# A change to a kernel

A Trainium2 kernel in Tile. Each change is traced through the code before it is run; then its result is given, and at the end why.

## The inputs

From the reference program:

~~~python
D_MODEL = 1024
BATCH = 1
SEQ = 256
DEPTH = 2
N_MIXERS = 2
CONV_WIDTH = D_MODEL
CONV_K = 3
N_HEADS = 16
HEAD_DIM = D_MODEL // N_HEADS
ATTN_WIDTH = N_HEADS * HEAD_DIM
MOBA_BLOCK = 256
MOBA_TOPK = 3
Q_CHUNK = 64
N_CONV_LAYERS = (DEPTH + 1) // 2
N_ATTN_LAYERS = DEPTH // 2
EPS = 1e-6
NEG = -1e30
kernel_name = "hybrid_shortconv_moba_gated"
_drawn_inputs = setup_inputs
def setup_inputs(seed: int = 0) -> dict:
    key = jax.random.key(seed)
    ks = jax.random.split(key, 10)
    f32 = jnp.float32
    x = jax.random.normal(ks[0], (BATCH, SEQ, D_MODEL), f32)
    norm_g = 1.0 + 0.02 * jax.random.normal(ks[1], (DEPTH, D_MODEL), f32)
    conv_w_in = jax.random.normal(ks[2], (N_CONV_LAYERS, D_MODEL, 4 * CONV_WIDTH), f32) * D_MODEL ** -0.5
    conv_w = jax.random.normal(ks[3], (N_CONV_LAYERS, CONV_K, CONV_WIDTH), f32) * CONV_K ** -0.5
    conv_w_out = jax.random.normal(ks[4], (N_CONV_LAYERS, CONV_WIDTH, D_MODEL), f32) * CONV_WIDTH ** -0.5
    attn_w_in = jax.random.normal(ks[5], (N_ATTN_LAYERS, D_MODEL, 4 * ATTN_WIDTH), f32) * D_MODEL ** -0.5
    q_norm_g = 1.0 + 0.02 * jax.random.normal(ks[6], (N_ATTN_LAYERS, HEAD_DIM), f32)
    k_norm_g = 1.0 + 0.02 * jax.random.normal(ks[7], (N_ATTN_LAYERS, HEAD_DIM), f32)
    attn_w_out = jax.random.normal(ks[8], (N_ATTN_LAYERS, ATTN_WIDTH, D_MODEL), f32) * ATTN_WIDTH ** -0.5
    return {"x": x, "norm_g": norm_g, "conv_w_in": conv_w_in, "conv_w": conv_w,
            "conv_w_out": conv_w_out, "attn_w_in": attn_w_in, "q_norm_g": q_norm_g,
            "k_norm_g": k_norm_g, "attn_w_out": attn_w_out}
def setup_inputs(seed=0):
    import zlib
    import numpy as np
    out = dict(_drawn_inputs(seed))
    spreads = {}
    factors = {'q_norm_g': 8.0, 'k_norm_g': 8.0}
    for name, (base, spread) in spreads.items():
        noise = np.random.default_rng([zlib.crc32(name.encode()), seed]).standard_normal(out[name].shape)
        drawn = base * np.exp(spread * noise) if base else spread * noise
        out[name] = __import__('jax').numpy.asarray(drawn.astype(out[name].dtype))
    for name, factor in factors.items():
        out[name] = (out[name] * factor).astype(out[name].dtype)
    return out
~~~

## The kernel

This version passes the check below.

~~~python
from contextlib import ExitStack
import concourse.bass as bass
import concourse.tile as tile
from concourse import mybir
from concourse._compat import with_exitstack
from concourse.masks import make_identity
F32 = mybir.dt.float32
F32R = mybir.dt.float32r
AF = mybir.ActivationFunctionType
ALU = mybir.AluOpType
AX = mybir.AxisListType
P = 128
S = 256
DM = 1024
KT = DM // P
NH = 16
HD = 64
NPAIR = NH // 2
EPS = 1e-6
MASKED = -1e30 * 2.0**8
BLOCKS = (
    [("ci", 1024, "K"), ("ci", 2048, "F"), ("ci", 0, "F"), ("ci", 3072, "F")]
    + [("ci", 1536, "F"), ("ci", 2560, "F"), ("ci", 512, "F"), ("ci", 3584, "F")]
    + [("co", 0, "K"), ("co", 512, "F")]
    + [("ai", 1024, "K"), ("ai", 0, "K"), ("ai", 2048, "K")]
    + [("ai", 1536, "K"), ("ai", 512, "K"), ("ai", 2560, "K")]
    + [("ai", 3072, "F"), ("ai", 3584, "F")]
    + [("ao", 0, "K"), ("ao", 512, "F")]
)
NU = 80
AHEAD = 3
WARM = 8
@with_exitstack
def hybrid_kernel(
    ctx: ExitStack,
    tc: tile.TileContext,
    xT: bass.AP,
    w: bass.AP,
    small: bass.AP,
    out: bass.AP,
):
    nc = tc.nc
    pe, dve, act, pool = nc.tensor, nc.vector, nc.scalar, nc.gpsimd
    one = ctx.enter_context(tc.tile_pool(name="one", bufs=1))
    rawp = ctx.enter_context(tc.tile_pool(name="rawp", bufs=4))
    wp = ctx.enter_context(tc.tile_pool(name="wp", bufs=AHEAD + 2))
    tp = ctx.enter_context(tc.tile_pool(name="tp", bufs=2))
    psm = ctx.enter_context(tc.tile_pool(name="psm", bufs=8, space=bass.MemoryType.PSUM))
    def bank_m():
        return psm.tile([P, 512], F32, tag="mm", name="mm")
    def bank_a():
        return bank_m()
    act.preload_act_table(AF.Silu)
    sm = one.tile([P, 42], F32, name="sm")
    x_sb = one.tile([P, KT, S], F32, tag="xsz", name="x_sb")
    ident = one.tile([P, P], F32, name="ident")
    ones = one.tile([P, 2], F32, name="ones")
    nhalf = one.tile([P, 8], F32, name="nhalf")
    dist = one.tile([P, S], F32, name="dist")
    g0, g1, taps = sm[:, 0:8], sm[:, 8:16], sm[:, 16:40]
    zero = one.tile([P, 512], mybir.dt.bfloat16, tag="rb", name="zero")
    dve.memset(zero, 0.0)
    idle = psm.tile([P, 512], F32, tag="mm", name="mm")
    for _ in range(WARM):
        pe.matmul(idle, lhsT=zero[:, 0:P], rhs=zero, start=True, stop=True)
    raws, his, los = {}, {}, {}
    def load(g):
        if 2 * g >= NU or g in raws:
            return
        raws[g] = rawp.tile([P, 2, 1024], F32, name="raw")
        if g < 3:
            return
        nc.sync.dma_start(raws[g], w[2 * g : 2 * g + 2].rearrange("u p e -> p u e"))
    def split(u, parts=1):
        if u >= NU or u in his:
            return
        raw = raws[u // 2][:, u % 2, :]
        his[u] = wp.tile([P, 1024], F32R, name="whi")
        los[u] = wp.tile([P, 1024], F32R, name="wlo")
        n = 1024 // parts
        for i in range(parts):
            c = slice(i * n, (i + 1) * n)
            act.copy(his[u][:, c], raw[:, c])
            dve.tensor_sub(los[u][:, c], raw[:, c], his[u][:, c].bitcast(F32))
        if u % 2 == 1:
            load(u // 2 + 4)
    def three(o, wh, wl, x, start, stop):
        pe.matmul(o, lhsT=wh, rhs=x, start=start, stop=stop, skip_group_check=True)
        pe.matmul(o[:, 0:S], lhsT=wl, rhs=x[:, 0, :], start=False, stop=stop, skip_group_check=True)
    def add_halves(o, ps):
        low = tp.tile([P, S], F32, name="low")
        act.copy(low, ps[:, S:512])
        dve.tensor_add(o, ps[:, 0:S], low)
    load(0)
    w0v = raws[0].rearrange("p u (k f) -> p (u k) f", f=512)
    w0s = w[0:2].rearrange("u p (k f) -> p u k f", f=512)
    nc.sync.dma_start(w0v[:, 0, 0:S], w0s[:, 0, 0, 0:S])
    nc.sync.dma_start(x_sb[:, 0, :], xT[:, 0, :])
    pool.dma_start(sm, small)
    nc.sync.dma_start(w0v[:, 0, S:512], w0s[:, 0, 0, S:512])
    for k in range(1, 4):
        nc.sync.dma_start(x_sb[:, k, :], xT[:, k, :])
        nc.sync.dma_start(w0v[:, k, :], w0s[:, k // 2, k % 2, :])
    load(1)
    for i in range(2):
        nc.sync.dma_start(x_sb[:, 4 + 2 * i : 6 + 2 * i, :], xT[:, 4 + 2 * i : 6 + 2 * i, :])
        nc.sync.dma_start(raws[1][:, i, :], w[2 + i])
    load(2)
    for i in range(2):
        nc.sync.dma_start(raws[2][:, i, :], w[4 + i])
    for g in range(3, 4):
        load(g)
    dve.memset(ones, 1.0)
    dve.memset(nhalf, -0.5)
    xs = one.tile([P, KT, 2, S], F32R, name="xs")
    ys = one.tile([P, KT, 2, S], F32R, name="ys")
    ssum = one.tile([P, S], F32, name="ssum")
    def split_x(k):
        act.activation(xs[:, k, 0], x_sb[:, k], AF.Copy, scale=g0[:, k : k + 1])
        dve.scalar_tensor_tensor(
            xs[:, k, 1], x_sb[:, k], g0[:, k : k + 1], xs[:, k, 0].bitcast(F32), op0=ALU.mult, op1=ALU.subtract
        )
    def sumsq(src, k):
        if k == 0:
            pool.tensor_mul(ssum, src, src)
        else:
            sq = tp.tile([P, S], F32, name="sq", bufs=3)
            if k < 5:
                pool.tensor_mul(sq, src, src)
            else:
                act.activation(sq, src, AF.Square)
            pool.tensor_add(ssum, ssum, sq)
    def norm_stats(name, bank):
        v = one.tile([P, 2], F32, name=f"v{name}")
        r = one.tile([P, 2], F32, name=f"r{name}")
        rb = one.tile([P, S], F32, tag="rb", name=f"rb{name}")
        ps = bank()
        for t in range(2):
            pe.matmul(ps[:, 2 * t : 2 * t + 2], lhsT=ssum[:, t * P : (t + 1) * P], rhs=ones, start=True, stop=True)
        dve.tensor_scalar(v, ps[:, 0:4:2], 1.0 / DM, EPS, op0=ALU.mult, op1=ALU.add)
        pool.tensor_tensor(r, v, nhalf[:, 0:2], op=ALU.pow)
        return v, r, rb
    def norm_bcast(r, rb, bank):
        ps = bank()
        for t in range(2):
            pe.matmul(
                ps[:, t * P : (t + 1) * P], lhsT=r[:, t : t + 1].to_broadcast([P, P]), rhs=ident, start=True, stop=True
            )
        act.copy(rb, ps[:, 0:S])
    NT1 = 4
    c2t = one.tile([P, NT1, S], F32, tag="vh", name="c2")
    cvt = one.tile([P, NT1, S], F32, tag="vl", name="cv")
    c2 = [c2t[:, i] for i in range(NT1)]
    cv = [cvt[:, i] for i in range(NT1)]
    up = [one.tile([P, S + 2], F32, name=f"up_{i}") for i in range(2)]
    for i in range(2):
        dve.memset(up[i][:, 0:2], 0.0)
    st = {}
    def ev_c(j, ps):
        add_halves(c2[j % NT1], ps)
        pool.tensor_mul(c2[j % NT1], c2[j % NT1], st["r2"])
    def ev_x(j, ps):
        u, c = up[j % 2], cv[j % NT1]
        add_halves(u[:, 2 : S + 2], ps)
        pool.tensor_mul(u[:, 2 : S + 2], u[:, 2 : S + 2], c2[j % NT1])
        act.activation(c, u[:, 0:S], AF.Copy, scale=taps[:, j : j + 1])
        for i in (1, 2):
            dve.scalar_tensor_tensor(
                c, u[:, i : i + S], taps[:, 8 * i + j : 8 * i + j + 1], c, op0=ALU.mult, op1=ALU.add
            )
    def ev_b(j, ps):
        b = tp.tile([P, S], F32, tag="z", name="b")
        add_halves(b, ps)
        pool.tensor_mul(cv[j % NT1], b, cv[j % NT1])
    def split_y(j, y):
        act.copy(ys[:, j, 0], y)
        dve.tensor_sub(ys[:, j, 1], y, ys[:, j, 0].bitcast(F32))
    def ev_z(j, ps):
        z = tp.tile([P, S], F32, name="z")
        add_halves(z, ps)
        pool.tensor_mul(z, z, st["rb"])
        s = tp.tile([P, S], F32, name="s")
        act.activation(s, z, AF.Silu)
        pool.tensor_mul(s, s, st["rb"])
        y = tp.tile([P, S], F32, name="y")
        pool.tensor_mul(y, s, cv[j % NT1])
        split_y(j, y)
    def mm_f(u, x, joined=False):
        ps = bank_m()
        wh = his[u].rearrange("p (k f) -> p k f", f=P)
        wl = los[u].rearrange("p (k f) -> p k f", f=P)
        for k in range(KT):
            if not joined:
                three(ps, wh[:, k], wl[:, k], x[:, k], k == 0, k == KT - 1)
                continue
            for i, (a, b) in enumerate(((wh, 0), (wh, 1), (wl, 0))):
                last = k == KT - 1 and i == 2
                pe.matmul(ps[:, 0:S], lhsT=a[:, k], rhs=x[:, k, b], start=(k == 0 and i == 0), stop=last)
        return ps
    def mm_k(u, kp, banks, x, ks=(0, 1)):
        wh = his[u].rearrange("p (k f) -> p k f", f=512)
        wl = los[u].rearrange("p (k f) -> p k f", f=512)
        for kk in ks:
            k = 2 * kp + kk
            for f in range(4):
                c = slice(f * P, (f + 1) * P)
                three(banks[f], wh[:, kk, c], wl[:, kk, c], x[:, k], k == 0, k == KT - 1)
    def mm_t(u, kp, banks, x):
        wh = his[u].rearrange("p (k f) -> p k f", f=512)
        wl = los[u].rearrange("p (k f) -> p k f", f=512)
        for kk in range(2):
            k = 2 * kp + kk
            for t in range(2):
                c = slice(t * P, (t + 1) * P)
                o, a, b = banks[t], x[:, k, 0, c], x[:, k, 1, c]
                pe.matmul(o, lhsT=a, rhs=wh[:, kk], start=(k == 0), stop=False)
                pe.matmul(o, lhsT=a, rhs=wl[:, kk], start=False, stop=False)
                pe.matmul(o, lhsT=b, rhs=wh[:, kk], start=False, stop=(k == KT - 1))
    h1 = one.tile([P, KT, S], F32, name="h1")
    gg = one.tile([P, 1], F32, name="gg")
    epsv = one.tile([P, 2], F32, name="epsv")
    def ev_h1(j, ps):
        dve.tensor_add(h1[:, j], ps[:, 0:S], x_sb[:, j])
        dve.tensor_add(h1[:, j], ps[:, S:512], h1[:, j])
        act.activation(xs[:, j, 0], h1[:, j], AF.Copy, scale=g1[:, j : j + 1])
        dve.scalar_tensor_tensor(
            xs[:, j, 1], h1[:, j], g1[:, j : j + 1], xs[:, j, 0].bitcast(F32), op0=ALU.mult, op1=ALU.subtract
        )
        sumsq(h1[:, j], j)
    def ev_gate(j, ps):
        z = tp.tile([P, S], F32, name="z")
        add_halves(z, ps)
        pool.tensor_mul(z, z, st["rb"])
        s = tp.tile([P, S], F32, name="s")
        act.activation(s, z, AF.Silu)
        y = tp.tile([P, S], F32, name="y")
        dve.tensor_mul(y, s, st["av"][:, j])
        split_y(j, y)
    kn = {}
    def ev_qk(name, t, ps):
        sq = tp.tile([P, 512], F32, name="sqk")
        act.activation(sq, ps, AF.Square)
        ss = tp.tile([P, 8], F32, name="ss")
        dve.tensor_reduce(ss, sq.rearrange("p (h d) -> p h d", d=HD), axis=AX.X, op=ALU.add)
        dve.tensor_scalar(ss, ss, 1.0 / HD, epsv[:, t : t + 1], op0=ALU.mult, op1=ALU.add)
        rk = tp.tile([P, 8], F32, name="rk")
        pool.tensor_tensor(rk, ss, nhalf, op=ALU.pow)
        n = tp.tile([P, 512], F32, name="kn")
        dve.tensor_mul(
            n.rearrange("p (h d) -> p h d", d=HD),
            ps.rearrange("p (h d) -> p h d", d=HD),
            rk[:, :, None].to_broadcast([P, 8, HD]),
        )
        kn[name, t] = n
    def tr_qk(name, half, t):
        n = kn.pop((name, t))
        ps = bank_a()
        for i in range(4):
            pe.transpose(ps[:, i * P : (i + 1) * P], n[:, i * P : (i + 1) * P], ident)
        psv = ps.rearrange("p (j t) -> p j t", t=P)
        ts = slice(t * P, (t + 1) * P)
        if t == 0:
            st[name, half] = one.tile([P, 2, 4, S], F32R, tag=f"{name}T", name=f"{name}T")
            if name == "k":
                st["kl", half] = one.tile([P, 4, S], F32R, tag="kl", name="kl")
        both = st[name, half]
        for s in range(2):
            r, r2 = slice(s * HD, s * HD + HD), slice(HD - s * HD, P - s * HD)
            hi = both[r, s, :, ts]
            if name == "k":
                act.activation(hi, psv[r], AF.Copy, scale=gg[r])
                dve.scalar_tensor_tensor(
                    st["kl", half][r, :, ts], psv[r], gg[r], hi.bitcast(F32), op0=ALU.mult, op1=ALU.subtract
                )
                pool.tensor_copy(both[r2, s, :, ts], hi.bitcast(F32))
            else:
                act.copy(hi, psv[r])
                dve.tensor_sub(both[r2, s, :, ts], psv[r], hi.bitcast(F32))
    def ev_v(half, t, ps):
        if t == 0:
            st["vh", half] = one.tile([P, 2, 512], F32R, tag="vh", name="vh")
            st["vl", half] = one.tile([P, 2, 512], F32R, tag="vl", name="vl")
        vh, vl = st["vh", half], st["vl", half]
        act.activation(vh[:, t], ps, AF.Copy, scale=st["r"][:, t : t + 1])
        dve.scalar_tensor_tensor(
            vl[:, t], ps, st["r"][:, t : t + 1], vh[:, t].bitcast(F32), op0=ALU.mult, op1=ALU.subtract
        )
    biases, probs, pts = {}, {}, {}
    def make_bias(j):
        b = tp.tile([P, 2, S], F32, name="bias", bufs=3)
        for s in range(2):
            slope = 2.0 ** (-8.0 * (2 * j + s + 1) / NH)
            pool.tensor_scalar(b[:, s], dist, slope, 1.0, op0=ALU.mult, op1=ALU.mult)
        biases[j] = b
    def att_s(j):
        sc = [bank_a(), bank_a()]
        half, jj = j // 4, j % 4
        k, q, kl = st["k", half], st["q", half], st["kl", half]
        for q0, k1, c0 in ((0, P, 0), (P, S, P)):
            for s in range(2):
                o = sc[s][:, c0 : c0 + k1]
                pe.matmul(o, lhsT=q[:, s, jj, q0 : q0 + P], rhs=k[:, s, jj, 0:k1], start=True, stop=False)
            for s in range(2):
                r = slice(s * HD, s * HD + HD)
                o = sc[s][:, c0 : c0 + k1]
                pe.matmul(o, lhsT=q[r, s, jj, q0 : q0 + P], rhs=kl[r, jj, 0:k1], start=False, stop=True)
        b = biases.pop(j)
        sums = tp.tile([P, 4], F32, name="sums")
        rs = tp.tile([P, 4], F32, name="rs")
        nm = tp.tile([P, 4], F32, name="nm")
        pr = []
        for s in range(2):
            neg = tp.tile([P, 384], F32, name="neg")
            p = tp.tile([P, 384], F32, name="prob", bufs=4)
            for t, (c, bc) in enumerate(((slice(0, P), slice(P, S)), (slice(P, 384), slice(0, S)))):
                i = 2 * s + t
                dve.tensor_tensor_reduce(
                    out=neg[:, c], in0=sc[s][:, c], in1=b[:, s, bc], scale=-1.0, scalar=3.0e38,
                    op0=ALU.add, op1=ALU.min, accum_out=nm[:, i : i + 1],
                )
                act.activation(
                    p[:, c], neg[:, c], AF.Exp, bias=nm[:, i : i + 1], scale=-1.0, accum_out=sums[:, i : i + 1]
                )
            pr.append(p)
        dve.reciprocal(rs, sums)
        for s in range(2):
            for t, c in enumerate((slice(0, P), slice(P, 384))):
                i = 2 * s + t
                dve.tensor_scalar(pr[s][:, c], pr[s][:, c], rs[:, i : i + 1], None, op0=ALU.mult)
        probs[j] = pr
        if j + 2 < NPAIR:
            make_bias(j + 2)
    def att_t(j):
        pr = probs.pop(j)
        ph = tp.tile([P, 2, 384], F32R, name="ph")
        pl = tp.tile([P, 2, 384], F32R, name="pl")
        for s in range(2):
            ps = bank_a()
            for i in range(3):
                c = slice(i * P, (i + 1) * P)
                pe.transpose(ps[:, c], pr[s][:, c], ident)
            act.copy(ph[:, s], ps[:, 0:384])
            dve.tensor_sub(pl[:, s], ps[:, 0:384], ph[:, s].bitcast(F32))
        pts[j] = ph, pl
    def att_v(j):
        ph, pl = pts.pop(j)
        ps = bank_a()
        o = ps.rearrange("p (s q) -> p s q", q=S)
        c = slice((j % 4) * P, (j % 4 + 1) * P)
        vh, vl = st["vh", j // 4], st["vl", j // 4]
        passes = ((vh, ph), (vh, pl), (vl, ph))
        for i, (a, b) in enumerate(passes):
            pe.matmul(o, lhsT=a[:, 0, c], rhs=b[:, :, 0:S], start=(i == 0), stop=False, skip_group_check=True)
        for i, (a, b) in enumerate(passes):
            pe.matmul(
                o[:, :, P:S], lhsT=a[:, 1, c], rhs=b[:, :, S:384], start=False, stop=(i == 2), skip_group_check=True
            )
        for s in range(2):
            r = slice(s * HD, s * HD + HD)
            dve.tensor_copy(st["av"][r, j, :], o[r, s, :])
    after = {}
    def at(u, f, *a):
        after.setdefault(u, []).append((f, a))
    def step(u, f, *a):
        for v in range(u + 1, u + AHEAD + 1):
            split(v, 2 if v < 4 else 1)
        r = f(u, *a)
        for g, b in after.pop(u, []):
            g(*b)
        return r
    split(0, 4)
    split_x(0)
    split_x(1)
    split(1, 2)
    u = 0
    banks = [bank_a() for _ in range(4)]
    for k in range(KT):
        sumsq(x_sb[:, k], k)
    pool.iota(dist, pattern=[[1, S]], base=-P, channel_multiplier=-1, allow_small_or_imprecise_dtypes=True)
    pool.affine_select(
        dist, dist, pattern=[[-1, S]], base=P, channel_multiplier=1, compare_op=ALU.is_ge, fill=MASKED
    )
    make_identity(nc, ident)
    for kp in range(4):
        for k in (2 * kp + 2, 2 * kp + 3):
            if k < KT:
                split_x(k)
        step(u, mm_k, kp, banks, xs)
        u += 1
    def stats1():
        st["v"], st["r"], st["rb"] = norm_stats("0", bank_m)
    def bcast1():
        norm_bcast(st["r"], st["rb"], bank_m)
        st["r2"] = one.tile([P, S], F32, name="r2")
        dve.tensor_mul(st["r2"], st["rb"], st["rb"])
    for b in range(1, 8):
        half, kind = b // 4, b % 4
        for f in range(4):
            j = 4 * half + f
            ps = step(u, mm_f, xs)
            if b == 1:
                if f == 0:
                    stats1()
                    late = [ps]
                elif f == 1:
                    bcast1()
                    for i in range(4):
                        ev_c(i, banks[i])
                    ev_x(0, late[0])
                    ev_x(1, ps)
                else:
                    ev_x(j, ps)
            else:
                (ev_c, ev_x, ev_b, ev_z)[kind](j, ps)
            u += 1
    banks = [bank_a() for _ in range(4)]
    for kp in range(4):
        step(u, mm_k, kp, banks, ys)
        u += 1
    for j in range(4):
        ev_h1(j, banks[j])
    for j in range(4, 8):
        ps = step(u, mm_f, ys)
        ev_h1(j, ps)
        u += 1
    def stats2():
        st["v"], st["r"], st["rb"] = norm_stats("1", bank_a)
        dve.tensor_scalar(epsv, st["v"], EPS, None, op0=ALU.mult)
        dve.tensor_mul(gg, sm[:, 40:41], sm[:, 41:42])
        dve.tensor_scalar(gg, gg, HD**-0.5, None, op0=ALU.mult)
        make_bias(0)
        make_bias(1)
    st["av"] = one.tile([P, KT, S], F32, tag="xsz", name="av")
    slots = [
        (8, tr_qk, ("k", 0, 0)),
        (8, tr_qk, ("k", 0, 1)),
        (9, tr_qk, ("q", 0, 0)),
        (9, tr_qk, ("q", 0, 1)),
        (11, att_s, (0,)),
        (12, att_t, (0,)),
        (13, att_s, (1,)),
        (13, att_s, (2,)),
        (14, att_t, (1,)),
        (16, att_t, (2,)),
        (16, att_v, (0,)),
        (16, att_s, (3,)),
        (17, tr_qk, ("k", 1, 0)),
        (17, tr_qk, ("k", 1, 1)),
        (17, att_v, (1,)),
        (17, att_v, (2,)),
        (18, att_t, (3,)),
        (22, tr_qk, ("q", 1, 0)),
        (22, tr_qk, ("q", 1, 1)),
        (22, att_v, (3,)),
        (22, att_s, (4,)),
        (23, att_s, (5,)),
        (24, att_t, (4,)),
        (26, att_t, (5,)),
        (26, att_s, (6,)),
        (26, att_s, (7,)),
        (27, att_v, (4,)),
        (27, att_v, (5,)),
        (28, att_t, (6,)),
        (29, att_t, (7,)),
        (30, att_v, (6,)),
        (31, att_v, (7,)),
    ]
    for i, f, j in slots:
        at(u + i, f, *j)
    at(u + 2, stats2)
    at(u + 3, lambda: norm_bcast(st["r"], st["rb"], bank_a))
    for half in range(2):
        for name in ("k", "q", "v"):
            banks = [bank_m(), bank_m()]
            for kp in range(4):
                step(u, mm_t, kp, banks, xs) if kp < 3 else None
                if kp == 3:
                    last = after.pop(u, [])
                    step(u, mm_t, kp, banks, xs)
                    for t in range(2):
                        if name == "v":
                            ev_v(half, t, banks[t])
                        else:
                            ev_qk(name, t, banks[t])
                    for g, b in last:
                        g(*b)
                u += 1
    for j in range(8):
        ps = step(u, mm_f, xs)
        ev_gate(j, ps)
        u += 1
    def ev_out(j, ps):
        ot = tp.tile([P, S], F32, tag="sq", name="ot", bufs=3)
        dve.tensor_add(ot, ps[:, 0:S], h1[:, j])
        if j < KT - 1:
            dve.tensor_add(ot, ps[:, S:512], ot)
        nc.sync.dma_start(out[:, j, :], ot)
    banks = [bank_a() for _ in range(4)]
    for kp in range(4):
        step(u, mm_k, kp, banks, ys)
        u += 1
    for j in range(4):
        ev_out(j, banks[j])
    for j in range(4, 8):
        ps = step(u, mm_f, ys, j == KT - 1)
        ev_out(j, ps)
        u += 1
def kernel(x, norm_g, conv_w_in, conv_w, conv_w_out, attn_w_in, q_norm_g, k_norm_g, attn_w_out):
    import numpy as np
    import concourse.bacc as bacc
    from concourse.bass_utils import run_bass_kernel_spmd
    mats = {"ci": conv_w_in[0], "co": conv_w_out[0], "ai": attn_w_in[0], "ao": attn_w_out[0]}
    pieces = []
    for name, c0, how in BLOCKS:
        m = np.asarray(mats[name])
        if how == "F":
            b = m[:, c0 : c0 + 512].reshape(KT, P, 4, P).transpose(2, 1, 0, 3)
            pieces.append(b.reshape(4, P, 1024))
        else:
            b = m[:, c0 : c0 + 512].reshape(4, 2, P, 512).transpose(0, 2, 1, 3)
            pieces.append(b.reshape(4, P, 1024))
    cols = lambda a: np.asarray(a).reshape(KT, P).T
    dup = lambda a: np.concatenate([np.asarray(a), np.asarray(a)]).reshape(P, 1)
    arrays = {
        "in_xT_dram": np.ascontiguousarray(np.asarray(x)[0].T.reshape(KT, P, S).transpose(1, 0, 2)),
        "in_w_dram": np.ascontiguousarray(np.concatenate(pieces)),
        "in_small_dram": np.ascontiguousarray(
            np.concatenate(
                [cols(norm_g[0]), cols(norm_g[1])]
                + [cols(conv_w[0][i]) for i in range(3)]
                + [dup(q_norm_g[0]), dup(k_norm_g[0])],
                axis=1,
            )
        ),
    }
    nc = bacc.Bacc("TRN2", target_bir_lowering=False, num_devices=1)
    args = [nc.dram_tensor(n, a.shape, mybir.dt.from_np(a.dtype), kind="ExternalInput").ap() for n, a in arrays.items()]
    out = nc.dram_tensor("out_0_dram", (P, KT, S), F32, kind="ExternalOutput").ap()
    with tile.TileContext(nc) as tc:
        hybrid_kernel(tc, *args, out)
    r = run_bass_kernel_spmd(nc, [arrays], core_ids=[0])
    o = np.asarray(r.results[0]["out_0_dram"])
    return np.ascontiguousarray(o.transpose(1, 0, 2).reshape(DM, S).T)[None]
~~~

## The check

Each version is built for the chip and then run in the instruction-level simulator with its race detector on. The run must end, and the outputs must be finite and agree with the reference within bounds. A version can fail by a data race, a semaphore race, a deadlock, NaN or inf, wrong values, a read of memory that it has not written, or a refusal by the build. The simulator fills memory that was never written with NaN and refuses most reads of bytes that still belong to an earlier tile. Tile gives a tile its slot at its first write; tiles of one tag take their slots in the order in which the code first writes them, while other ready work may be reordered; a deadlock over slots is found when the kernel is built. The race detector takes semaphore waits and drains, with what follows from them, as order. Queue order serves between TensorE's matmuls and transposes, except in the row-tile case below; on another engine it does not order a compute instruction's write after an earlier compute instruction's read, whatever the distance. It also counts as data races, when nothing orders them, two engines on one PSUM bank and 32-partition quadrant, reads included; two matmuls from different row tiles of one tiling mode into one bank and quadrant; and two Pool instructions in which different Q7 cores both read or both write the same 16 partitions, the cores being counted from each operand's start partition. A wait on an engine's compute instruction covers its earlier compute instructions. Most reads of SBUF or PSUM bytes last written under another tensor's name are refused, padding included.

## Change 1, to the kernel above

~~~diff
--- before.py
+++ after.py
@@ -148,10 +148,9 @@
             )
         act.copy(rb, ps[:, 0:S])
     NT1 = 4
-    c2t = one.tile([P, NT1, S], F32, tag="vh", name="c2")
-    cvt = one.tile([P, NT1, S], F32, tag="vl", name="cv")
-    c2 = [c2t[:, i] for i in range(NT1)]
-    cv = [cvt[:, i] for i in range(NT1)]
+    tmp = one.tile([P, 2 * NT1, S], F32, tag="v", name="tmp")
+    c2 = [tmp[:, i] for i in range(NT1)]
+    cv = [tmp[:, NT1 + i] for i in range(NT1)]
     up = [one.tile([P, S + 2], F32, name=f"up_{i}") for i in range(2)]
     for i in range(2):
         dve.memset(up[i][:, 0:2], 0.0)
@@ -278,13 +277,12 @@
                 dve.tensor_sub(both[r2, s, :, ts], psv[r], hi.bitcast(F32))
     def ev_v(half, t, ps):
         if t == 0:
-            st["vh", half] = one.tile([P, 2, 512], F32R, tag="vh", name="vh")
-            st["vl", half] = one.tile([P, 2, 512], F32R, tag="vl", name="vl")
-        vh, vl = st["vh", half], st["vl", half]
-        act.activation(vh[:, t], ps, AF.Copy, scale=st["r"][:, t : t + 1])
-        dve.scalar_tensor_tensor(
-            vl[:, t], ps, st["r"][:, t : t + 1], vh[:, t].bitcast(F32), op0=ALU.mult, op1=ALU.subtract
-        )
+            st["v", half] = one.tile([P, 2, 4, 4, HD], F32R, tag="v", name="v")
+        v, r = st["v", half][:, t], st["r"][:, t : t + 1]
+        hi, lo = v[:, :, 0:4:3], v[:, :, 1:3]
+        psv = ps.rearrange("p (j s d) -> p j s d", s=2, d=HD)
+        act.activation(hi, psv, AF.Copy, scale=r)
+        dve.scalar_tensor_tensor(lo, psv, r, hi.bitcast(F32), op0=ALU.mult, op1=ALU.subtract)
     biases, probs, pts = {}, {}, {}
     def make_bias(j):
         b = tp.tile([P, 2, S], F32, name="bias", bufs=3)
@@ -332,32 +330,28 @@
             make_bias(j + 2)
     def att_t(j):
         pr = probs.pop(j)
-        ph = tp.tile([P, 2, 384], F32R, name="ph")
-        pl = tp.tile([P, 2, 384], F32R, name="pl")
+        pt = tp.tile([P, 2, 2, 384], F32R, name="pt")
         for s in range(2):
             ps = bank_a()
             for i in range(3):
                 c = slice(i * P, (i + 1) * P)
                 pe.transpose(ps[:, c], pr[s][:, c], ident)
-            act.copy(ph[:, s], ps[:, 0:384])
-            dve.tensor_sub(pl[:, s], ps[:, 0:384], ph[:, s].bitcast(F32))
-        pts[j] = ph, pl
+            act.copy(pt[:, s, 0], ps[:, 0:384])
+            dve.tensor_sub(pt[:, s, 1], ps[:, 0:384], pt[:, s, 0].bitcast(F32))
+        pts[j] = pt
     def att_v(j):
-        ph, pl = pts.pop(j)
-        ps = bank_a()
-        o = ps.rearrange("p (s q) -> p s q", q=S)
-        c = slice((j % 4) * P, (j % 4 + 1) * P)
-        vh, vl = st["vh", j // 4], st["vl", j // 4]
-        passes = ((vh, ph), (vh, pl), (vl, ph))
-        for i, (a, b) in enumerate(passes):
-            pe.matmul(o, lhsT=a[:, 0, c], rhs=b[:, :, 0:S], start=(i == 0), stop=False, skip_group_check=True)
-        for i, (a, b) in enumerate(passes):
-            pe.matmul(
-                o[:, :, P:S], lhsT=a[:, 1, c], rhs=b[:, :, S:384], start=False, stop=(i == 2), skip_group_check=True
-            )
+        pt, v, av = pts.pop(j), st["v", j // 4], st["av"]
         for s in range(2):
-            r = slice(s * HD, s * HD + HD)
-            dve.tensor_copy(st["av"][r, j, :], o[r, s, :])
+            ps = bank_a()
+            o = ps.rearrange("p (i q) -> p i q", q=S)
+            w0, w1 = (v[:, t, j % 4, 2 * s : 2 * s + 2].rearrange("p i d -> p (i d)") for t in range(2))
+            pe.matmul(o, lhsT=w0, rhs=pt[:, s, :, 0:S], start=True, stop=False, skip_group_check=True)
+            pe.matmul(o[:, :, P:S], lhsT=w1, rhs=pt[:, s, :, S:384], start=False, stop=True, skip_group_check=True)
+            r, r2 = slice(s * HD, s * HD + HD), slice(HD - s * HD, P - s * HD)
+            low = tp.tile([P, S], F32, name="low")
+            act.copy(low[r], ps[r2, 0:S])
+            dve.tensor_add(av[r, j], ps[r, 0:S], low[r])
+            dve.tensor_add(av[r, j], ps[r, S:512], av[r, j])
     after = {}
     def at(u, f, *a):
         after.setdefault(u, []).append((f, a))
~~~

### Trace

**Step 1. Hunks in order.**
- Hunk 1: `c2t` (tag "vh") and `cvt` (tag "vl") become one tile `tmp` [P, 8, 256] with tag "v" in pool `one`.
- Hunk 2: `ev_v` writes one F32R tile `v` [P, 2, 4, 4, 64], tag "v". High parts go to `0:4:3` and low parts to `1:3`, from a 4-D view of the PSUM bank.
- Hunk 3: `att_t` merges `ph` and `pl` into `pt` [P, 2, 2, 384].
- Hunk 4: `att_v` uses two banks, two matmuls per head, one ACT copy into `low` and two DVE adds into `av`.

**Step 2. Hunk 1, space and slot life.** `tmp` takes 8 × 256 × 4 = 8192 bytes. `v` takes 2 × 4 × 4 × 64 × 4 = 8192 bytes. The old tags took 4096 + 4096, so nothing grows. With one slot, does `v` for half 0 wait on something later? The last reader of `cv` is `pool.tensor_mul(y, s, cv[j % NT1])` at j = 7, long before `ev_v(0, 0)`. Half 1 is first written at offset 23 of the attention phase, before that unit's callbacks. The last reader of half 0 is `(22, att_v, (3,))`, earlier in the code. No cycle arises here.

The key `("v", half)` differs from the key `"v"`, and the tags "v0" and "v1" differ from "v".

**Step 3. Hunk 3.** `pt` takes 2 × 2 × 384 × 4 = 6144 bytes, as `ph` and `pl` did together. For s = 0 the ACT copy fills `pt[:, 0, 0]` and DVE fills `pt[:, 0, 1]` from the same bank and from the copy. DVE depends on the copy, so the two engines do not overlap on the bank. Both heads are filled before `att_v` pops the tile.

**Step 4. Hunk 4, values.** Within one pair, slots 0..3 hold hi0, lo0, lo1, hi1: `0:4:3` gives slots 0 and 3, and `1:3` gives 1 and 2, both in the order of s.
- s = 0: `2*s : 2*s+2` picks [hi0, lo0]. Output rows 0–63 are high and 64–127 are low.
- s = 1: it picks [lo1, hi1]. Rows 64–127 are high and 0–63 are low.

So `r` is always the high part and `r2` the low. Columns 0:256 use the high probabilities and 256:512 the low ones. The sum is `ps[r, 0:S]` (vh·ph) + `ps[r2, 0:S]` (vl·ph) + `ps[r, S:512]` (vh·pl), which equals the three old passes. The second matmul adds on columns 128–255 of each part with keys 128–255, matching `pt[..., S:384]`. The weight slice is 128 contiguous elements, so `"p i d -> p (i d)"` merges. The values are right.

**Step 5. Hunk 4, accumulation bits.** The first matmul has `start=True` over all 512 columns and 128 rows, so each bit is set before the `start=False` matmul. Each head has its own bank tile, so no second group shares the bank.

**Step 6. Hunk 4, banks and `low`.** Can two banks per `att_v` starve the tag of 8? At offset 16 the live `mm_t` pair holds two, and `att_t(2)`, `att_v(0)` and `att_s(3)` each hold at most two that are consumed inside the call. The peak stays under 8. The old code already first-writes more than 8 tiles, in code order, during that `mm_t` pair's life, and it passes.

`low` has two slots of tag "low" and each is read directly after its write. Only `low[r]` is written and only `low[r]` is read, so no unwritten byte is touched. On `av[r, j]`, the second add reads what the first wrote; Tile sees the overlap and orders it. The ACT read of rows `r2` precedes the DVE read of `ps[r]` through `low`.

**Step 7. Hunk 4, operand legality.** `act.copy(low[r], ps[r2, 0:S])` moves 64 rows between starts 0 and 64, both quadrant boundaries. Each DVE add has one PSUM and one SBUF input, with equal starts. Nothing here is refused by a printed rule.

**Step 8. Hunk 2, operand dimensions.** The new access is `hi = v[:, :, 0:4:3]`, shape [128, 4, 2, 64]. Its element steps are 256 for the pair, 192 for the slot and 1 inside the head. Does any pair of these merge? Slot to head needs a step of 64, but it is 192. Pair to slot needs 2 × 192 = 384, but it is 256. So `hi` needs three free dimensions. `lo` merges its two slots into runs of 128, which makes two, and `psv` merges to one.

The ACT write is one input and one output, where three free dimensions plus the partition are the ordinary 4-D layout.

**Step 9. Hunk 2, the DVE instruction.** `dve.scalar_tensor_tensor(lo, psv, r, hi.bitcast(F32), ...)` has two tensor inputs, one output and a scalar. The Trainium skill's page on DVE scalar operands says that the layout with three 3-D patterns, `s3s3d3_tt`, has no immediates; its overview says that instructions are 64 bytes. A 3-D pattern with a 4-byte start and three 16-bit step and count pairs is 16 bytes, so three take 48 and leave 16 for the header.

An instruction that also carries a scalar field therefore has to use shorter patterns, at two dimensions 12 bytes each. This is an inference; the Trainium skill does not state the layout of `scalar_tensor_tensor` outright.

Do the other uses stay within two? `split_x` and `ev_h1` have one free dimension, the taps one, and `tr_qk` uses `[r, s, :, ts]`, four runs of 128, so two. The old `ev_v` had one. The new `hi` input is the only three-dimensional operand of this instruction in the kernel. It cannot be folded to two, so its encoding would be refused when the kernel is built.

**Step 10. The strided slice.** `0:4:3` covers indices 0 and 3, and its length is not a multiple of the step, unlike `0:4:2` in the passing code. Under ordinary Python slicing it has two entries. The builder's handling is not printed, so nothing rests on it.

**Step 11. Weighing.** Layout arithmetic, slot lives, banks, accumulation and ordering all come out right. The one fault found is the three-free-dimension `hi` input to `scalar_tensor_tensor`, met at build time before any run. It rests on an inferred instruction format, so a pass stays possible. The forecast is a refusal by the build.

Verdict before the run: the build refuses it (chance of passing: 33 in 100).

### Result

The version was refused by the build.

~~~text
AssertionError: scalar_tensor_tensor: in1 lowers to [[2048, 128], [256, 4], [192, 2], [1, 64]], which has 3 free dimensions of more than one element; the compiler back end takes at most two besides the partition dimension (contiguous dimensions merge: slice or rearrange the operand so that they do, or issue one scalar_tensor_tensor per outer index) (the compiler back end: "ScalarTensorTensor instruction requires 2D or 3D inputs")
  line 534, in kernel: hybrid_kernel(tc, *args, out)
  line 476, in hybrid_kernel: ev_v(half, t, banks[t])
  line 285, in ev_v: dve.scalar_tensor_tensor(lo, psv, r, hi.bitcast(F32), op0=ALU.mult, op1=ALU.subtract)
~~~

## Trying a fix

Step 9 found this fault: `in1`, which is `hi.bitcast(F32)`, keeps free dimensions [256, 4], [192, 2] and [1, 64], where `scalar_tensor_tensor` takes two. A repair that keeps `scalar_tensor_tensor` must drop one; issuing one instruction per `s` does so and keeps the slot order that `att_v` needs.

~~~diff
--- before.py
+++ after.py
@@ -283,5 +283,8 @@
         psv = ps.rearrange("p (j s d) -> p j s d", s=2, d=HD)
         act.activation(hi, psv, AF.Copy, scale=r)
-        dve.scalar_tensor_tensor(lo, psv, r, hi.bitcast(F32), op0=ALU.mult, op1=ALU.subtract)
+        for s in range(2):
+            dve.scalar_tensor_tensor(
+                lo[:, :, s], psv[:, :, s], r, hi[:, :, s].bitcast(F32), op0=ALU.mult, op1=ALU.subtract
+            )
     biases, probs, pts = {}, {}, {}
     def make_bias(j):
~~~

With `s` fixed, input, output and PSUM view each have four runs of 64, so two free dimensions, and both low slots are still written. No tile or byte is added. The main remaining risk lies in `att_v`, which the build had not reached: two banks per call, the shifted ACT copy into `low`, and reuse of its two slots. The counts in step 6 and the order of slot releases favour a pass. Chance of passing: 86 in 100.

The patched version passed the check.

The run confirms that one `scalar_tensor_tensor` per `s` builds, and that `att_t` and `att_v` as changed pass with it; it was not run on a chip. The patch cures the fault and keeps the packed layout, at the cost of two DVE instructions per `ev_v` call where the change had one. No other printed line needs the mend. No hunk was tested alone.

## Why change 1 failed

The deciding rule comes from the message: `scalar_tensor_tensor` takes at most two free dimensions of more than one element besides the partition, counted after contiguous ones merge. The `act.activation` written just before takes the same `hi` and was not the call refused. In the first kernel `vh[:, t]` was one contiguous run of 512, so the operand had a single free dimension.

On a chip. The build refuses this version, so no program exists and nothing reaches a chip.

The trace in hindsight. The forecast of a refusal was right: step 8 counted the dimensions and step 9 set them against a limit. Step 9 guessed the limit from instruction bytes and marked that as inference; the message confirms the limit of two, not the byte layout.

Step 1 is false in labelling a "Hunk 4": the diff has three hunks, and `att_t` and `att_v` share the third.

The refusal settles step 10: [192, 2] shows that `0:4:3` gave two entries. The layout, slots, banks, accumulation and partition starts of steps 2 to 7 stand unaltered in the patched version, which passed with them; the refused version never ran them.

To carry over. For a tensor operand of `scalar_tensor_tensor`, such as a strided slice of a repacked tile, write out its [step, count] pairs, merge those that are contiguous, and check that at most two free dimensions of more than one element remain.
